# A change to a kernel

A Trainium2 kernel in raw Bass. Each change is traced through the code before it is run; then its result is given, and at the end why.

## The inputs

From the reference program:

~~~python
D_MODEL = 1024
BATCH = 1
SEQ = 256
DEPTH = 2
HEAD_DIM = 64
H_SB = 4
H_FOX = 4
H_MLA = 4
H_DIL = 4
N_HEADS_OUT = H_SB + H_FOX + H_MLA + H_DIL
D_MIX = N_HEADS_OUT * HEAD_DIM
Q_BLOCK = 128
ROPE_THETA = 10000.0
MLA_Q_LORA = 256
MLA_KV_LORA = 128
MLA_NOPE = 64
MLA_ROPE = 32
MLA_V = HEAD_DIM
DIL_BRANCHES = ((128, 1), (512, 4), (2048, 16))
N_BR = len(DIL_BRANCHES)
N_SB = 3 * H_SB * HEAD_DIM
N_FOX = 3 * H_FOX * HEAD_DIM + H_FOX
N_MLA = MLA_Q_LORA + MLA_KV_LORA + MLA_ROPE
N_DIL = 3 * N_BR * H_DIL * HEAD_DIM
N_IN = N_SB + N_FOX + N_MLA + N_DIL
N_GROUPS = 4
EXPERTS_PER_GROUP = 4
N_EXPERTS = N_GROUPS * EXPERTS_PER_GROUP
TOP_K = 2
D_EXPERT = 512
MOE_BLOCK = 256
LN_EPS = 1e-5
RMS_EPS = 1e-6
D_FF = ((8 * D_MODEL // 3 + 127) // 128) * 128
FFN_HALF = 0.5
N_SUB = 3
ML_HEADS = 4
ML_QK = D_MODEL // 2
ML_V = D_MODEL
ML_DK = ML_QK // ML_HEADS
ML_DV = ML_V // ML_HEADS
ML_CHUNK = 64
ML_IN = 2 * ML_QK + 2 * ML_V + 2 * ML_HEADS
MB_EXPAND = 2
MB_GROUPS = 4
def setup_inputs(seed=0):
    out = dict(first_inputs(seed))
    for name, value in second_inputs(seed + 1).items():
        if name != "x":
            out[name + "_2"] = value
    return out
def setup_inputs(seed=0):
    import zlib
    import numpy as np
    out = dict(_drawn_inputs(seed))
    spreads = {}
    factors = {'b_forget': 3.361,
     'g_cq': 7.152,
     'g_ckv': 5.346,
     'g_head': 4.293,
     'b_group': 8.0,
     'b_expert': 8.0,
     'mb_conv_b_2': 8.0,
     'mb_D_2': 3.714}
    for name, (base, spread) in spreads.items():
        noise = np.random.default_rng([zlib.crc32(name.encode()), seed]).standard_normal(out[name].shape)
        drawn = base * np.exp(spread * noise) if base else spread * noise
        out[name] = __import__('jax').numpy.asarray(drawn.astype(out[name].dtype))
    for name, factor in factors.items():
        out[name] = (out[name] * factor).astype(out[name].dtype)
    return out
~~~

## The kernel

This version passes the check below. Parts that the changes do not touch are left out, as marked.

~~~python
from contextlib import ExitStack, contextmanager
import numpy as np
import concourse.bass as bass
from concourse import mybir
F32 = mybir.dt.float32
F32R = mybir.dt.float32r
ALU = mybir.AluOpType
ACT = mybir.ActivationFunctionType
AX = mybir.AxisListType.X
P = 128
RAW = 3
SPLIT = 2
# ... lines 13 to 15 left out
class Tally:
    def __init__(self):
        self.count, self.around = 0, []
    def at(self, more=0, times=1, per=1):
        value = times * ((self.count + more) // per)
        for i, n in self.around:
            value = i * (n * times // per) + value
        return value
    def add(self, n=1):
        self.count += n
TALLIES = ("raw", "piece", "proj", "tr_act", "tr_dve", "turn", "row", "y", "mlp", "pe_step",
           "act_step", "dve_step", "head", "ada")
class Tallies:
    def __init__(self):
        self.raw, self.piece, self.proj = Tally(), Tally(), Tally()
        self.tr_act, self.tr_dve, self.turn, self.row = Tally(), Tally(), Tally(), Tally()
        self.y, self.mlp, self.head, self.ada = Tally(), Tally(), Tally(), Tally()
        self.pe_step, self.act_step, self.dve_step = Tally(), Tally(), Tally()
        self.all = (self.raw, self.piece, self.proj, self.tr_act, self.tr_dve, self.turn, self.row,
# ... lines 35 to 38 left out
    def add(self, **more):
        for name, n in more.items():
            self.all[TALLIES.index(name)].add(n)
    @contextmanager
    def loop(self, engine, n, per):
        before = self.counts()
# ... lines 45 to 88 left out
def build(nc, A, out):
    S, D = A["x"].shape[1:]
    L = A["w_in"].shape[0]
    NT = S // P
    KD = D // P
# ... lines 94 to 97 left out
    N_IN = A["w_in"].shape[2]
# ... lines 99 to 101 left out
    MB_DI, MB_G, MB_H = 2048, 4, 32
    ROWS = 19
    LN1G, LN1B, LN2G, LN2B, PRE, POST, ADAB = 0, 1, 2, 3, 4, 7, 10
    assert (S, D, L, NT) == (256, 1024, 2, 2)
    ctx = ExitStack()
    with ctx:
# ... lines 108 to 111 left out
        def at(name, shape, dtype, where):
            return nc.alloc_sbuf_tensor_at(name, shape, dtype, offset=where)
# ... lines 114 to 120 left out
        X = sb("X", [P, NT, D])
        Y = sb("Y", [P, NT, D])
        proj_all, proj_at = region("proj", NT * N_IN)
        feat_all, feat_at = region("feat", 28 * S)
        wide, wide_at = region("wide", 4096)
        heads_all, heads_at = region("heads", 6 * 384)
# ... lines 127 to 130 left out
        heads = heads_all[:, :].rearrange("p (b n) -> p b n", n=384)
# ... lines 132 to 151 left out
        ident = sb("ident", [P, P])
# ... lines 153 to 155 left out
        rows = sb("rows", [P, L, D])
        rowT = sb("rowT", [32, 2, S])
# ... lines 158 to 173 left out
        rs = sb("rs", [P, 3, 32])
# ... lines 175 to 180 left out
        ps = ctx.enter_context(nc.psum_tensor("ps", [P, 8, 512], F32))
        w_router = temp[:, 0:L * KD * 20].rearrange("p (l k n) -> p l k n", l=L, k=KD)
        heads_out = wide[:, 0:2048].rearrange("p (t h d) -> p t h d", t=NT, h=16)
        dil_out = wide[:, 2048:3584].rearrange("p (b t h d) -> p b t h d", b=3, t=NT, h=4)
# ... lines 185 to 202 left out
        row_ready = sem("row_ready")
        row_used = sem("row_used")
# ... lines 205 to 210 left out
        y_used = sem("y_used")
# ... lines 212 to 229 left out
        decay_row = sem("decay_row")
        decay_ready = sem("decay_ready")
# ... lines 232 to 282 left out
        def products_ready(eng, t, more=1):
            eng.wait_ge(piece_done, t.piece.at(more + SPLIT))
        KH = KD // 2
        x_lhs = lambda b, tt: (XTh[:, b, tt * P:(tt + 1) * P], XTl[:, b, tt * P:(tt + 1) * P])
        def project_sync(sp, t, w, c0, widths):
            for n in widths:
                for k0 in range(0, w.shape[0], KH * P):
                    load_piece(sp, t, blocks_of(w[k0:k0 + KH * P, c0:c0 + n]))
                c0 += n
# ... lines 292 to 310 left out
        def project_move(eng, t, split, tt, widths, take, depth=2):
# ... lines 312 to 326 left out
        def projected(eng, t):
            eng.wait_ge(proj_act, t.proj.at(1))
            eng.wait_ge(proj_dve, t.proj.at(1))
        def to_proj(eng, tt, c0, widths):
            starts = [c0 + sum(widths[:j]) for j in range(len(widths))]
# ... lines 332 to 337 left out
        def transpose_tensor(pe, t, groups):
            for g, blocks in enumerate(groups):
# ... lines 340 to 344 left out
                for n, c, src in blocks:
                    last = nc.tensor.transpose(ps[0:n, bank, c:c + src.shape[0]], src, ident[:, :])
# ... lines 347 to 352 left out
        def transposed_move_scalar(act, t, groups):
            for g, moves in enumerate(groups):
                if g % 2 == 0:
                    act.wait_ge(tr_to_act, t.tr_act.at(1))
                    for dst, n, c0, c1, scale in moves:
                        if scale is None:
                            last = nc.scalar.copy(dst, ps[0:n, 4, c0:c1])
                        else:
                            last = nc.scalar.activation(dst, ps[0:n, 4, c0:c1], ACT.Copy, scale=scale)
# ... lines 362 to 365 left out
        def transposed_move_vector(dve, t, groups):
            for g, moves in enumerate(groups):
                if g % 2 == 1:
                    dve.wait_ge(tr_to_dve, t.tr_dve.at(1))
                    for dst, n, c0, c1, scale in moves:
                        if scale is None:
                            last = nc.vector.tensor_copy(dst, ps[0:n, 5, c0:c1])
                        else:
                            last = nc.vector.tensor_scalar(dst, ps[0:n, 5, c0:c1], scale, None, ALU.mult)
# ... lines 375 to 405 left out
        def turn_tensor(pe, t, groups):
            for g, blocks in enumerate(groups):
                pe.wait_ge(turned_lo, t.turn.at(1))
                for c, src in blocks:
                    last = nc.tensor.transpose(ps[:, 4 + g % 2, c:c + P], src, ident[:, :])
# ... lines 411 to 413 left out
        def turn_scalar(act, t, groups):
            for g, moves in enumerate(groups):
                act.wait_ge(turned, t.turn.at(1))
                for high, low, c0, c1, scale in moves:
                    src = ps[:, 4 + g % 2, c0:c1]
# ... lines 419 to 424 left out
        def turn_vector(dve, t, groups):
            for g, moves in enumerate(groups):
                dve.wait_ge(turned_hi, t.turn.at(1))
                for high, low, c0, c1, scale in moves:
                    src = ps[:, 4 + g % 2, c0:c1]
# ... lines 430 to 436 left out
        def row_tensor(pe, t, layer, r):
            pe.wait_ge(row_used, t.row.at(1))
            pe.wait_ge(y_used, t.y.at(0, 2) + 2)
            for h in range(2):
                last = nc.tensor.matmul(ps[:, 6 + h, :],
                                        ident[:, r:r + 1].to_broadcast([P, P]),
                                        rows[:, layer, h * 512:(h + 1) * 512], start=True, stop=True)
            last.then_inc(row_ready, 1)
            t.add(row=1)
        ROW = ps[:, 6:8, :].rearrange("p b n -> p (b n)")
        def rsqrt_scalar(act, t, n):
            act.wait_ge(dve_did, t.dve_step.at())
            nc.scalar.activation(rs[:, 1, 0:n], rs[:, 0, 0:n], ACT.Ln)
            act.drain()
            nc.scalar.activation(rs[:, 2, 0:n], rs[:, 1, 0:n], ACT.Exp, scale=-0.5).then_inc(act_did, 1)
# ... lines 452 to 477 left out
        def layer_norm_vector(dve, t):
            dve.drain()
            for tt in range(NT):
                for h in range(2):
                    nc.vector.bn_stats(stats[:, tt, h, :], Y[:, tt, h * 512:(h + 1) * 512])
# ... lines 483 to 486 left out
            nc.vector.tensor_scalar(rs[:, 0, 0:NT], mv[:, :, 1], 1e-5, None, ALU.add).then_inc(dve_did, 1)
            t.add(dve_step=1, act_step=1)
            dve.wait_ge(act_did, t.act_step.at())
            for tt in range(NT):
                nc.vector.tensor_scalar(Y[:, tt, :], Y[:, tt, :], mv[:, tt, 0:1], rs[:, 2, tt:tt + 1],
                                        ALU.subtract, ALU.mult)
            dve.drain()
            dve.wait_ge(row_ready, t.row.at(1))
            for tt in range(NT):
                last = nc.vector.tensor_tensor(Y[:, tt, :], Y[:, tt, :], ROW, ALU.mult)
            last.then_inc(row_used, 1)
            dve.drain()
            dve.wait_ge(row_ready, t.row.at(2))
            for tt in range(NT):
                last = nc.vector.tensor_tensor(X[:, tt, :], Y[:, tt, :], ROW, ALU.add)
            last.then_inc(row_used, 1)
            t.add(row=2, dve_step=1)
            dve.drain().then_inc(dve_did, 1)
        def layer_norm_scalar(act, t):
            t.add(dve_step=1)
            rsqrt_scalar(act, t, NT)
            t.add(row=2, dve_step=1)
        def layer_norm_tensor(pe, t, layer, g):
            row_tensor(pe, t, layer, g)
            row_tensor(pe, t, layer, g + 1)
# ... lines 512 to 515 left out
        def up_sync(sp, t, w, n):
            if n == 512:
                load_piece(sp, t, blocks_of(w[0:KH * P, :]))
                load_piece(sp, t, blocks_of(w[KH * P:D, :]))
# ... lines 520 to 536 left out
        def mlp_turn_tensor(pe, t, n):
            pe.wait_ge(h_ready, t.mlp.at(2))
            pe.wait_ge(hT_ready, t.mlp.at(1))
            for b in range(n // P):
                for tt in range(NT):
                    c = (b % 2) * S + tt * P
                    last = nc.tensor.transpose(ps[:, 4 + b // 2, c:c + P],
                                               mlp_h[:, tt, b * P:(b + 1) * P], ident[:, :])
            last.then_inc(hT_psum, 1)
            t.add(mlp=1)
        def mlp_down_tensor(pe, t, n, ada=None):
            pe.wait_ge(hT_ready, t.mlp.at(1))
            for h in range(2):
                split_arrived(pe, t)
                wh, wl = parts(t, 512)
                for tt in range(NT):
                    pe.wait_ge(y_used, t.y.at(0, 2) + (tt + 1))
# ... lines 554 to 585 left out
        def y_vector(dve, t, h, weight, piece):
            for tt in range(NT):
# ... lines 588 to 591 left out
                yy = Y[:, tt, h * 512:(h + 1) * 512]
                nc.vector.scalar_tensor_tensor(yy, ps[:, 6 + tt, :], weight(tt), yy,
                                               ALU.mult, ALU.add).then_inc(y_used, 1)
            t.add(y=1)
        def ada_sync(sp, t, l, a, quarter):
            sp.wait_ge(h_ready, t.mlp.at(1))
            for j in range(3):
                sp.wait_ge(ada_read, t.ada.at(0, 3) + (j + 1))
                sp.dma_start(ada_ring[:, j, :].rearrange("p (k n) -> p k n", n=S),
                             blocks_of(A["ada_w_2"][l][:, bass.ds(a * D + quarter * 256 + 3 * j * D, 256)])
                             ).then_inc(ada_loaded[j], 16)
            t.add(ada=1)
        def ada_pool(pool, t, quarter):
            pool.wait_ge(ada_used, t.ada.at(1))
            for j in range(3):
# ... lines 607 to 609 left out
                nc.gpsimd.tensor_tensor(w, w, c_feat[:, :].unsqueeze(2).to_broadcast([P, KD, S]), ALU.mult)
# ... lines 611 to 624 left out
        def ada_rows_vector(dve, t, l, a, quarter):
            dve.wait_ge(ada_psum, t.ada.at(1))
            for j in range(3):
                row = rows[:, l, bass.ds(quarter * 256, 256)]
                last = nc.vector.scalar_tensor_tensor(
                    row, ps[:, 4 + j // 2, (j % 2) * S:(j % 2 + 1) * S],
                    ident[:, bass.ds(a + (ADAB + 3 * j), 1)], row, ALU.mult, ALU.add)
# ... lines 632 to 634 left out
        def stage_sync(sp, t, w1, w3, w2, n, ada=None):
# ... lines 636 to 640 left out
            load_piece(sp, t, blocks_of(w2[:, 512:D]))
# ... lines 642 to 658 left out
        def stage_vector(dve, t, weight, ada=None):
# ... lines 660 to 665 left out
            y_vector(dve, t, 0, weight, 5)
# ... lines 667 to 669 left out
            y_vector(dve, t, 1, weight, 6)
# ... lines 671 to 680 left out
        def mlp_sync(sp, t, n, rest, w1, w3, w2, w1r=None, w3r=None, w2r=None, ada=None):
# ... lines 682 to 693 left out
            if rest:
                stage_sync(sp, t, w1r, w3r, w2(n - 1), rest)
                load_piece(sp, t, blocks_of(w2r[:, 0:512]))
                load_piece(sp, t, blocks_of(w2r[:, 512:D]))
            else:
                load_piece(sp, t, blocks_of(w2(n - 1)[:, 0:512]))
                load_piece(sp, t, blocks_of(w2(n - 1)[:, 512:D]))
# ... lines 701 to 707 left out
        def mlp_tensor(pe, t, n, rest, ada=False):
            pe.wait_ge(row_used, t.row.at(1))
# ... lines 710 to 752 left out
        def mlp_vector(dve, t, n, rest, weight, ada=None):
# ... lines 754 to 761 left out
            if ada is not None:
                stage_vector(dve, t, weight(0))
                with ada_loop(dve, t, 3, 4) as (a, q):
                    stage_vector(dve, t, weight(a * 4 + q + 1), (ada, a, q))
                with t.loop(dve, n - 14, per_stage(False)) as i:
                    stage_vector(dve, t, weight(i + 13))
            else:
                with t.loop(dve, n - 1, per_stage(False)) as i:
                    stage_vector(dve, t, weight(i))
            if rest:
# ... lines 772 to 775 left out
                y_vector(dve, t, 0, weight(n - 1), 3)
                split_vector(dve, t, 1024)
                y_vector(dve, t, 1, weight(n - 1), 4)
# ... lines 779 to 783 left out
            last_weight = weight(n if rest else n - 1)
# ... lines 785 to 791 left out
        q_mla = heads[:, 0:2, :]
        k_mla = heads[:, 2:4, :]
# ... lines 794 to 820 left out
        def attention_prepare_tensor(pe, t):
            x_transpose_tensor(pe, t, X)
            project_tensor(pe, t, x_lhs, W_IN)
            projected(pe, t)
# ... lines 825 to 849 left out
        def attention_prepare_scalar(act, t, l):
            project_first(act, t, split_scalar, W_IN)
            turn_scalar(act, t, x_groups(X)[1])
# ... lines 853 to 855 left out
            projected(act, t)
# ... lines 857 to 895 left out
        def attention_prepare_vector(dve, t, l):
            project_first(dve, t, split_vector, W_IN)
            turn_vector(dve, t, x_groups(X)[1])
# ... lines 899 to 901 left out
            projected(dve, t)
# ... lines 903 to 905 left out
            nc.vector.tensor_tensor(u, proj[:, :, FOX + 768:FOX + 772],
                                    b_forget[:, l, :].unsqueeze(1).to_broadcast([P, NT, 4]), ALU.add)
# ... lines 908 to 913 left out
            nc.vector.tensor_scalar(rs[:, 0, 0:2], small[:, 7, 0:2], 1.0 / DQ, 1e-6, ALU.mult, ALU.add)
            nc.vector.tensor_scalar(rs[:, 0, 2:4], small[:, 7, 2:4], 1.0 / DKV, 1e-6, ALU.mult, ALU.add)
# ... lines 916 to 918 left out
            for i, (c, n) in enumerate(((CQ, DQ), (CKV, DKV))):
                for tt in range(NT):
                    nc.vector.tensor_scalar(proj[:, tt, c:c + n], proj[:, tt, c:c + n],
                                            rs[:, 2, 2 * i + tt:2 * i + tt + 1], None, ALU.mult)
# ... lines 923 to 927 left out
            nc.vector.tensor_scalar(rowT[0:4, 0, :], ps[0:4, 0, 0:S], 8.0, None, ALU.mult)
            nc.vector.tensor_scalar(rowT[0:4, 1, :], ps[0:4, 0, 0:S], -8.0, None, ALU.mult)
            v = proj[:, :, DIL:DIL + 1536].rearrange("p t (h d) -> p t h d", d=HD)
            for tt in range(NT):
                rotate(dve, v[:, tt, :, 0:32], v[:, tt, :, 32:64],
                       rope64[:, tt, 0:32].unsqueeze(1).to_broadcast([P, 24, 32]),
                       rope64[:, tt, 32:64].unsqueeze(1).to_broadcast([P, 24, 32]), [P, 24, 32])
# ... lines 935 to 941 left out
            projected(dve, t)
# ... lines 943 to 945 left out
            for tt in range(NT):
                qr = q_mla[:, tt, :].rearrange("p (h d) -> p h d", d=96)
                rotate(dve, qr[:, :, 64:80], qr[:, :, 80:96],
                       rope32[:, tt, 0:16].unsqueeze(1).to_broadcast([P, 4, 16]),
                       rope32[:, tt, 16:32].unsqueeze(1).to_broadcast([P, 4, 16]), [P, 4, 16])
                kc = k_mla[:, tt, :].rearrange("p (h d) -> p h d", d=96)
                nc.vector.tensor_copy(kc[:, :, 0:64], kv[:, tt, :].rearrange("p (h d) -> p h d", d=P)[:, :, 0:64])
                nc.vector.tensor_copy(kc[:, :, 64:96], kr[:, tt, :].unsqueeze(1).to_broadcast([P, 4, 32]))
# ... lines 954 to 959 left out
        sb_w = heads[:, 0:4, :]
# ... lines 961 to 1028 left out
        logits = lambda i: heads[:, i % 2, :]
        probs = lambda i: heads[:, 2 + i % 2, :]
        probsT = lambda i: heads[:, 4 + i % 2, :]
        def softmax_heads_tensor(pe, t):
            def scores(i):
# ... lines 1034 to 1038 left out
                for tt, (c0, nk) in enumerate(((0, P), (P, S))):
                    out = ps[:, i % 2, c0:c0 + nk]
                    last = nc.tensor.matmul(out, q[:, tt * P:(tt + 1) * P], k[:, 0:nk],
                                            start=True, stop=(f is None))
                    if f is not None:
                        pick = ident[0:4, f:f + 1]
                        nc.tensor.matmul(out, rowT[0:4, 0, tt * P:(tt + 1) * P],
                                         pick.to_broadcast([4, nk]), start=False, stop=False)
                        last = nc.tensor.matmul(out, pick.to_broadcast([4, P]), rowT[0:4, 1, 0:nk],
                                                start=False, stop=True)
                last.then_inc(scores_ready, 1)
            def turn(i):
# ... lines 1051 to 1053 left out
                for c in range(3):
                    last = nc.tensor.transpose(ps[:, 2 + i % 2, c * P:(c + 1) * P],
                                               probs(i)[:, c * P:(c + 1) * P], ident[:, :])
# ... lines 1057 to 1072 left out
        def softmax_heads_scalar(act, t):
            def exponentials(i):
# ... lines 1075 to 1077 left out
                for tt, (c0, c1) in enumerate(((0, P), (P, 384))):
                    last = nc.scalar.activation(probs(i)[:, c0:c1], logits(i)[:, c0:c1], ACT.Exp,
# ... lines 1080 to 1092 left out
        def softmax_heads_vector(dve, t):
            def mask(i):
# ... lines 1095 to 1100 left out
                for tt, (c0, c1) in enumerate(((0, P), (P, 384))):
                    last = nc.vector.tensor_reduce(nmax[:, i, tt:tt + 1], logits(i)[:, c0:c1], AX, ALU.max,
                                                   negate=True)
                last.then_inc(logits_ready, 1)
            def use(i):
# ... lines 1106 to 1108 left out
                nc.vector.tensor_tensor(HEADS[i]["out"], ps[:, 6 + i % 2, 0:2 * HD].rearrange("p (t d) -> p t d", t=NT),
                                        rden[:, i, :].unsqueeze(2).to_broadcast([P, NT, HD]),
# ... lines 1111 to 1121 left out
        def head_blocks(l):
            src = lambda b, tt: wide[:, tt * D + b * P:tt * D + (b + 1) * P]
# ... lines 1124 to 1130 left out
        def attention_finish_scalar(act, t, l):
# ... lines 1132 to 1138 left out
            nc.scalar.activation(temp[:, 0:2048], wide[:, 0:2048], ACT.Square).then_inc(act_did, 1)
# ... lines 1140 to 1143 left out
            def take(j, src):
                return nc.scalar.copy(Y[:, 0, j * 512:(j + 1) * 512], src)
            project_move(act, t, split_scalar, 0, OUT, take)
            mlp_first(act, t, split_scalar)
        def attention_finish_vector(dve, t, l):
# ... lines 1149 to 1158 left out
            nc.vector.tensor_tensor(lse[:, 0:3, :], lse[:, 0:3, :], m.unsqueeze(1).to_broadcast([P, 3, 8]),
# ... lines 1160 to 1167 left out
            nc.vector.tensor_tensor(lse[:, 0:3, :], lse[:, 0:3, :], total.unsqueeze(1).to_broadcast([P, 3, 8]),
                                    ALU.mult)
            dve.drain().then_inc(dve_did, 1)
            for b in range(3):
                w = lse3[:, b, :, :].rearrange("p h t -> p t h").unsqueeze(3).to_broadcast([P, NT, 4, HD])
# ... lines 1173 to 1182 left out
            nc.vector.tensor_scalar(rs[:, 0, 0:32], small[:, 7, 0:32], 1.0 / HD, 1e-6, ALU.mult,
                                    ALU.add).then_inc(dve_did, 1)
            dve.wait_ge(act_did, t.act_step.at(4))
            w3 = wide[:, 0:2048].rearrange("p (n d) -> p n d", d=HD)
            nc.vector.tensor_tensor(w3, w3, rs[:, 2, 0:32].unsqueeze(2).to_broadcast([P, 32, HD]), ALU.mult)
# ... lines 1188 to 1190 left out
            def take(j, src):
                s = slice(j * 512, (j + 1) * 512)
                return nc.vector.scalar_tensor_tensor(Y[:, 1, s], X[:, 1, s], ALPHA, src, ALU.mult, ALU.add)
            project_move(dve, t, split_vector, 1, OUT, take)
            projected(dve, t)
            nc.vector.scalar_tensor_tensor(Y[:, 0, :], X[:, 0, :], ALPHA, Y[:, 0, :], ALU.mult, ALU.add)
            mlp_first(dve, t, split_vector)
        def route_tensor(pe, t, l):
            x_transpose_tensor(pe, t, X)
# ... lines 1200 to 1206 left out
        def route_scalar(act, t):
            turn_scalar(act, t, x_groups(X)[1])
# ... lines 1209 to 1215 left out
        def route_vector(dve, t, l):
            turn_vector(dve, t, x_groups(X)[1])
# ... lines 1218 to 1225 left out
            wide_ = lambda a, n: a.to_broadcast([P, NT, n])
            ranks = lambda n: rank[:, 0:n].unsqueeze(1).to_broadcast([P, NT, n])
            TT, TS = nc.vector.tensor_tensor, nc.vector.tensor_scalar
            def choose(dst, values, best, n):
                TT(dst, values, wide_(best, n), ALU.is_ge)
                dve.drain()
                TT(dst, dst, ranks(n), ALU.mult)
# ... lines 1233 to 1235 left out
                TT(dst, dst, wide_(top, n), ALU.is_equal)
                dve.drain()
            dve.wait_ge(pe_did, t.pe_step.at(1))
            TT(lg, ps[:, 0:2, 0:20], b_router[:, l, :].unsqueeze(1).to_broadcast([P, NT, 20]), ALU.add)
# ... lines 1240 to 1243 left out
            TT(gexp, glog, wide_(first, 4), ALU.subtract).then_inc(dve_did, 1)
# ... lines 1245 to 1248 left out
            for tt in range(NT):
                e = elog[:, tt, :].rearrange("p (g e) -> p g e", e=4)
                TT(e, e, group[:, tt, :].unsqueeze(2).to_broadcast([P, 4, 4]), ALU.add)
# ... lines 1252 to 1260 left out
            TT(d, second, first, ALU.subtract).then_inc(dve_did, 1)
# ... lines 1262 to 1264 left out
            TT(first, first, gsum, ALU.mult)
# ... lines 1266 to 1268 left out
            TT(second, first, d, ALU.mult)
            dve.drain()
            TT(one, one, wide_(first, 16), ALU.mult)
            TT(other, other, wide_(second, 16), ALU.mult)
            dve.drain()
            TT(gate[:, :, :], one, other, ALU.add)
            TS(Y[:, :, :], X[:, :, :], ALPHA, None, ALU.mult)
# ... lines 1276 to 1298 left out
            layer_norm_scalar(act, t)
        def first_layer_vector(dve, t, l):
            attention_prepare_vector(dve, t, l)
            stick_vector(dve, t)
            softmax_heads_vector(dve, t)
            attention_finish_vector(dve, t, l)
            layer_norm_vector(dve, t)
            route_vector(dve, t, l)
            mlp_vector(dve, t, E, 0, lambda e: lambda tt: gate[:, tt, bass.ds(e, 1)], l)
            layer_norm_vector(dve, t)
        scale1 = temp[:, 0:D]
        flat = proj_all[:, :]
        post = flat[:, 2 * N_IN - D:2 * N_IN]
        def squares_scalar(act, t, buf):
            act.wait_ge(dve_did, t.dve_step.at())
            for tt in range(NT):
                nc.scalar.activation(temp[:, (1 + tt) * D:(2 + tt) * D], buf[:, tt, :], ACT.Square,
                                     accum_out=small[:, 7, tt:tt + 1])
            act.drain().then_inc(act_did, 1)
            t.add(act_step=1, dve_step=1)
            rsqrt_scalar(act, t, NT)
        def root_vector(dve, t, n, width, add=1e-6):
            t.add(act_step=1)
            dve.wait_ge(act_did, t.act_step.at())
            nc.vector.tensor_scalar(rs[:, 0, 0:n], small[:, 7, 0:n], 1.0 / width, add, ALU.mult,
# ... lines 1324 to 1332 stand in the diff
            squares_scalar(act, t, X)
# ... lines 1334 to 1358 stand in the diff
            first(dve, t, split_vector)
            turn_vector(dve, t, x_groups(Y)[1])
            if clear:
                nc.vector.memset(Y[:, :, :], 0.0)
                dve.drain()
        def after_tensor(pe, t):
            t.add(act_step=2, dve_step=3)
        def after_scalar(act, t):
# ... lines 1367 to 1382 stand in the diff
        def ffn_sync(sp, t, l, f):
            w1, w3, w2 = A["ffn_w1_2"][l, f], A["ffn_w3_2"][l, f], A["ffn_w2_2"][l, f]
            mlp_sync(sp, t, FULL, REST, lambda i: w1[:, bass.ds(i * 512, 512)],
                     lambda i: w3[:, bass.ds(i * 512, 512)], lambda i: w2[bass.ds(i * 512, 512), :],
                     w1[:, FULL * 512:DFF], w3[:, FULL * 512:DFF], w2[FULL * 512:DFF, :])
        one_weight = lambda i: lambda tt: 1.0
        ML_QK, ML_V = ML_HEADS * ML_DK, ML_HEADS * ML_DV
        ML_W = [512] * 6 + [8]
        ML_GATE = 2 * ML_QK + 2 * ML_V
        mlp_proj = flat[:, 0:NT * (ML_GATE + 8)].rearrange("p (t n) -> p t n", t=NT)
        gates_i, gates_f, F_tok, a_tok = (small[:, 8 + i, 0:8] for i in range(4))
        by_tile = lambda a: a.rearrange("p (t h) -> p t h", t=NT)
        ml_out = wide[:, 0:2 * D].rearrange("p (t n) -> p t n", t=NT)
        def to_buffer(buf, tt, widths):
            starts = [sum(widths[:j]) for j in range(len(widths))]
            def take(j, src):
                dst = buf[:, tt, starts[j]:starts[j] + widths[j]]
                return nc.scalar.copy(dst, src) if tt == 0 else nc.vector.tensor_copy(dst, src)
            return take
        def qk_blocks():
            src = lambda b, tt: mlp_proj[:, tt, b * P:(b + 1) * P]
            reads, _ = pairs(src, lambda b: feat[:, b, :], 8)
            return reads, [[(feat[:, b:b + 2, :].rearrange("p b s -> p (b s)"), P, 0, 2 * S, None)]
                           for b in range(0, 8, 2)]
        def ml_blocks():
# ... lines 1408 to 1412 left out
        def mlstm_tensor(pe, t):
            project_tensor(pe, t, x_lhs, ML_W)
            projected(pe, t)
# ... lines 1416 to 1418 left out
            for tt in range(NT):
                for st in range(NT):
                    last = nc.tensor.matmul(ps[:, 0, 4 * tt:4 * tt + 4], cum[:, st, tt * P:(tt + 1) * P],
                                            small[:, 6, 4 * st:4 * st + 4], start=(st == 0), stop=(st == NT - 1))
            last.then_inc(pe_did, 1)
            pe.wait_ge(dve_did, t.dve_step.at(3))
            for tt in range(NT):
                last = nc.tensor.transpose(ps[0:4, 1, tt * P:(tt + 1) * P], a_tok[:, 4 * tt:4 * tt + 4], ident[:, :])
# ... lines 1427 to 1429 left out
            for h in range(ML_HEADS):
                q, k = feat[:, h, :], feat[:, 4 + h, :]
                pick = ident[0:4, h:h + 1].to_broadcast([4, P])
                for tt, (c0, nk) in enumerate(((0, P), (P, S))):
                    nc.tensor.matmul(ps[:, 0, c0:c0 + nk], pick, rowT[0:4, 0, 0:nk], start=True, stop=True)
                    last = nc.tensor.matmul(ps[:, 1, c0:c0 + nk], q[:, tt * P:(tt + 1) * P], k[:, 0:nk],
# ... lines 1436 to 1438 left out
                for c in range(3):
                    last = nc.tensor.transpose(ps[:, 2, c * P:(c + 1) * P], heads[:, 2, c * P:(c + 1) * P],
                                               ident[:, :])
                last.then_inc(pe_did, 1)
                pe.wait_ge(act_did, t.act_step.at(2))
                pv_tensor(ps[:, 3, :], heads[:, 4, :],
# ... lines 1445 to 1452 left out
        def mlstm_scalar(act, t):
# ... lines 1454 to 1458 left out
            for h in range(ML_HEADS):
                act.wait_ge(dve_did, t.dve_step.at(1))
                for tt, (c0, c1) in enumerate(((0, P), (P, 384))):
                    nc.scalar.activation(heads[:, 1, c0:c1], heads[:, 0, c0:c1], ACT.Exp,
# ... lines 1463 to 1466 left out
                nc.scalar.copy(heads[:, 4, :], ps[:, 2, 0:384]).then_inc(act_did, 1)
                t.add(pe_step=3, act_step=2, dve_step=3)
            projected(act, t)
# ... lines 1470 to 1472 left out
            nc.scalar.activation(temp[:, 0:2 * D], wide[:, 0:2 * D], ACT.Square)
# ... lines 1474 to 1479 left out
            project_move(act, t, split_scalar, 0, OUT, lambda j, src: nc.scalar.copy(Y[:, 0, j * 512:(j + 1) * 512], src))
        def mlstm_vector(dve, t):
            project_move(dve, t, split_vector, 1, ML_W, to_buffer(mlp_proj, 1, ML_W))
            project_first(dve, t, split_vector, OUT)
            projected(dve, t)
            transposed_move_vector(dve, t, qk_blocks()[1])
            TT = nc.vector.tensor_tensor
            gates = mlp_proj[:, :, ML_GATE:ML_GATE + 8]
            for g, dst in ((0, gates_i), (1, gates_f)):
                TT(by_tile(dst), gates[:, :, 4 * g:4 * g + 4],
                   b_gate[:, 4 * g:4 * g + 4].unsqueeze(1).to_broadcast([P, NT, 4]), ALU.add)
# ... lines 1491 to 1499 left out
            TT(a_tok, gates_i, F_tok, ALU.subtract).then_inc(dve_did, 1)
            dve.wait_ge(pe_did, t.pe_step.at(2))
            nc.vector.tensor_copy(rowT[0:4, 0, :], ps[0:4, 1, 0:S]).then_inc(dve_did, 1)
            t.add(pe_step=2, dve_step=3)
            for h in range(ML_HEADS):
                dve.wait_ge(pe_did, t.pe_step.at(1))
                TT(heads[:, 0, :], ps[:, 0, 0:384], masks[:, 0, :], ALU.add)
                dve.drain()
                for tt, (c0, c1) in enumerate(((0, P), (P, 384))):
                    nc.vector.tensor_reduce(nmax[:, h, tt:tt + 1], heads[:, 0, c0:c1], AX, ALU.max, negate=True)
# ... lines 1510 to 1512 left out
                TT(den[:, h, :], nmax[:, h, :], by_tile(F_tok)[:, :, h], ALU.subtract)
                dve.drain().then_inc(dve_did, 1)
                dve.wait_ge(act_did, t.act_step.at(1))
                nc.vector.scalar_tensor_tensor(heads[:, 2, :], ps[:, 1, 0:384], ML_DK ** -0.5, heads[:, 1, :],
                                               ALU.mult, ALU.mult)
                dve.drain()
                for tt, (c0, c1) in enumerate(((0, P), (P, 384))):
                    nc.vector.tensor_reduce(den[:, h, tt:tt + 1], heads[:, 2, c0:c1], AX, ALU.add)
# ... lines 1521 to 1523 left out
                TT(den[:, h, :], den[:, h, :], rden[:, h, :], ALU.max)
# ... lines 1525 to 1536 left out
            nc.vector.tensor_reduce(small[:, 7, 0:8], temp[:, 0:2 * D].rearrange("p (n d) -> p n d", d=ML_DV),
                                    AX, ALU.add)
            dve.drain()
            nc.vector.tensor_scalar(rs[:, 0, 0:8], small[:, 7, 0:8], 1.0 / ML_DV, 1e-6, ALU.mult,
# ... lines 1541 to 1543 left out
            w3 = wide[:, 0:2 * D].rearrange("p (n d) -> p n d", d=ML_DV)
            TT(w3, w3, rs[:, 2, 0:8].unsqueeze(2).to_broadcast([P, 8, ML_DV]), ALU.mult)
            dve.drain().then_inc(dve_did, 1)
            t.add(act_step=1, dve_step=2)
            TT(ml_out, ml_out, mlp_proj[:, :, 2 * ML_QK + ML_V:ML_GATE], ALU.mult)
            dve.drain().then_inc(dve_did, 1)
            turn_vector(dve, t, ml_blocks()[1])
            project_move(dve, t, split_vector, 1, OUT, lambda j, src: nc.vector.tensor_copy(Y[:, 1, j * 512:(j + 1) * 512], src))
            projected(dve, t)
# ... lines 1553 to 1555 left out
        xs = wide[:, :].rearrange("p (t n) -> p t n", t=NT)
# ... lines 1557 to 1578 left out
        def mamba_tensor(pe, t):
            project_tensor(pe, t, x_lhs, Z_W)
            projected(pe, t)
# ... lines 1582 to 1589 left out
                        last = product(ps[:, j % 4, i * S:(i + 1) * S], (wh[:, b, s], wl[:, b, s]),
                                       (XTh[:, b, :], XTl[:, b, :]), start=(b == 0), stop=(b == KD - 1))
                last.then_inc(piece_done, 1)
                t.add(raw=1, piece=1)
            pe.wait_ge(conv_read, MB_CB)
            project_tensor(pe, t, x_lhs, [32])
            pe.wait_ge(conv_done, MB_CB)
            transpose_tensor(pe, t, xs_blocks()[0])
            transposed(pe, t)
            projected(pe, t)
            for g in range(MB_G):
                Bg, Cg = feat[:, 16 + g, :], feat[:, 20 + g, :]
                nc.tensor.matmul(ps[:, g, 0:S], Bg[:, 0:P], Cg, start=True, stop=True)
                last = nc.tensor.matmul(ps[:, g, S:384], Bg[:, P:S], Cg[:, P:S], start=True, stop=True)
            last.then_inc(pe_did, 1)
            pe.wait_ge(dve_did, t.dve_step.at(3))
            dA = tok32(dtA)
            for tt in range(NT):
                for st in range(NT):
                    nc.tensor.matmul(ps[:, 6, 32 * tt:32 * tt + 32], mid[:, st, tt * P:(tt + 1) * P],
                                     dA[:, st, :], start=(st == 0), stop=(st == NT - 1))
            for st in range(NT):
                last = nc.tensor.matmul(ps[0:32, 7, 0:S], dA[:, st, :], mid[:, st, :],
                                        start=(st == 0), stop=(st == NT - 1))
            last.then_inc(pe_did, 1)
# ... lines 1615 to 1636 stand in the diff
            turn_tensor(pe, t, mb_blocks()[0])
            m_lhs = lambda b, tt: (MTh[:, b, tt * P:(tt + 1) * P], MTl[:, b, tt * P:(tt + 1) * P])
            project_tensor(pe, t, m_lhs, OUT, depth=4)
        def mamba_scalar(act, t):
            project_move(act, t, split_scalar, 0, Z_W, to_buffer(mb_z, 0, Z_W))
            split_scalar(act, t)
            split_scalar(act, t)
            for j in range(MB_CB // 2):
                split_scalar(act, t, PIECE if j < MB_CB // 2 - 2 else KH * 32)
                for b in (2 * j, 2 * j + 1):
                    act.wait_ge(conv_read, b + 1)
                    nc.scalar.activation(feat[:, b, :], conv_acc[:, b % 6, :], ACT.Silu,
                                         bias=conv_b[:, b:b + 1]).then_inc(conv_done, 1)
                used(t)
            projected(act, t)
            nc.scalar.activation(mb_z, mb_z, ACT.Silu)
            project_move(act, t, split_scalar, 0, [32], lambda j, src: nc.scalar.copy(tok32(dt_tok)[:, 0, :], src))
            project_first(act, t, split_scalar, OUT)
            transposed_move_scalar(act, t, xs_blocks()[1])
            softplus_scalar(act, t, 64)
            act.drain()
            nc.scalar.activation(A_log, A_log, ACT.Exp).then_inc(act_did, 1)
            t.add(pe_step=2, act_step=1, dve_step=3)
            for h in range(MB_H):
                act.wait_ge(decay_ready, h + 1)
                if h >= 2:
                    act.wait_ge(weights_ready, h - 1)
                nc.scalar.activation(heads[:, 2 + h % 2, :], heads[:, h % 2, :], ACT.Exp).then_inc(decays, 1)
# ... lines 1665 to 1676 left out
            project_move(act, t, split_scalar, 0, OUT,
                         lambda j, src: nc.scalar.copy(Y[:, 0, j * 512:(j + 1) * 512], src), depth=4)
        def mamba_vector(dve, t):
            TT, STT = nc.vector.tensor_tensor, nc.vector.scalar_tensor_tensor
# ... lines 1681 to 1683 left out
            for j in range(MB_CB // 2):
                split_vector(dve, t, PIECE if j < MB_CB // 2 - 2 else KH * 32)
                products_ready(dve, t)
                for i in range(2):
# ... lines 1688 to 1693 left out
                    for d in (1, 2, 3):
                        dve.drain()
                        last = STT(acc[:, d:S], src[:, 0:S - d], conv_w[:, 3 - d, b:b + 1], acc[:, d:S],
                                   ALU.mult, ALU.add)
                    last.then_inc(conv_read, 1)
                used(t)
            project_move(dve, t, split_vector, 1, [32], lambda j, src: nc.vector.tensor_copy(tok32(dt_tok)[:, 1, :], src))
            projected(dve, t)
            project_first(dve, t, split_vector, OUT)
            transposed_move_vector(dve, t, xs_blocks()[1])
            TT(tok32(small[:, 0, :]), tok32(dt_tok), dt_bias.unsqueeze(1).to_broadcast([P, NT, 32]), ALU.add)
            dve.drain()
            softplus_vector(dve, t, 64)
            t.add(act_step=1)
            dve.wait_ge(act_did, t.act_step.at())
            nc.vector.tensor_copy(dt_tok, small[:, 5, :])
            STT(tok32(dtA), tok32(small[:, 5, :]), -1.0, A_log.unsqueeze(1).to_broadcast([P, NT, 32]),
                ALU.mult, ALU.mult).then_inc(dve_did, 1)
            dve.wait_ge(pe_did, t.pe_step.at(1))
            nc.vector.tensor_copy(bc, ps[:, 0:4, 0:384])
            dve.drain().then_inc(dve_did, 1)
            dve.wait_ge(pe_did, t.pe_step.at(2))
            nc.vector.tensor_copy(a_mid, ps[:, 6, 0:64])
            nc.vector.tensor_copy(rowT[0:32, 0, :], ps[0:32, 7, 0:S])
            dve.drain().then_inc(dve_did, 1)
            t.add(pe_step=2, dve_step=3)
            am, dts = tok32(a_mid), tok32(dt_tok)
            def exponent(h):
                dve.wait_ge(decay_row, h + 1)
# ... lines 1723 to 1729 stand in the diff
                dve.wait_ge(decays, h + 1)
                if h >= 2:
                    dve.wait_ge(state_out, h - 1)
                for st, (c0, c1) in enumerate(((0, S), (S, 384))):
                    last = STT(heads[:, 4 + h % 2, c0:c1], heads[:, 2 + h % 2, c0:c1], dts[:, st, h:h + 1],
                               bc[:, h // (MB_H // MB_G), c0:c1], ALU.mult, ALU.mult)
                last.then_inc(weights_ready, 1)
            def use(h):
                dve.wait_ge(state_out, h + 1)
                x = xs[:, :, h * HD:(h + 1) * HD]
                STT(x, x, D_skip[:, h:h + 1], ps[:, 6 + h % 2, 0:2 * HD].rearrange("p (t d) -> p t d", t=NT),
                    ALU.mult, ALU.add).then_inc(state_used, 1)
            exponent(0)
            for h in range(MB_H):
                if h + 1 < MB_H:
                    exponent(h + 1)
                weights(h)
                if h >= 1:
                    use(h - 1)
            use(MB_H - 1)
            dve.drain()
            TT(xs, xs, mb_z, ALU.mult)
            dve.drain().then_inc(dve_did, 1)
            t.add(act_step=1, dve_step=1)
            dve.wait_ge(act_did, t.act_step.at())
            nc.vector.tensor_scalar(rs[:, 0, 0:8], small[:, 7, 0:8], 1.0 / 512, 1e-6, ALU.mult,
# ... lines 1756 to 1758 left out
            w3 = wide[:, :].rearrange("p (n d) -> p n d", d=512)
            TT(w3, w3, rs[:, 2, 0:8].unsqueeze(2).to_broadcast([P, 8, 512]), ALU.mult)
# ... lines 1761 to 1764 left out
            project_move(dve, t, split_vector, 1, OUT,
                         lambda j, src: nc.vector.tensor_copy(Y[:, 1, j * 512:(j + 1) * 512], src), depth=4)
            projected(dve, t)
        def loads():
# ... lines 1769 to 1791 left out
            for i, n in enumerate(("ln1_g", "ln1_b", "ln2_g", "ln2_b")):
                out.append((rows[i:i + 1, :, :], a[n].unsqueeze(0)))
            for r, n in ((PRE, "norm_pre_2"), (POST, "norm_post_2")):
                out.append((rows[r:r + 3, :, :], a[n].rearrange("l s d -> s l d")))
            out.append((rows[ADAB:ADAB + 9, :, :], a["ada_b_2"].rearrange("l (r d) -> r l d", d=D)))
# ... lines 1797 to 1801 left out
        SECOND = [(l, s) for l in range(L) for s in range(3)]
# ... lines 1803 to 1807 left out
        def _(sp):
# ... lines 1809 to 1811 left out
            for l, s in SECOND:
# ... lines 1813 to 1819 left out
            sp.dma_start(out[0].rearrange("(t p) d -> p t d", p=P), X[:, :, :]).then_inc(stored, 16)
            sp.wait_ge(stored, 16)
        @block.gpsimd
        def _(pool):
            t = Tallies()
            nc.gpsimd.memset(rows[:, :, :], 0.0).then_inc(ones_set, 1)
# ... lines 1826 to 1841 left out
        def _(pe):
# ... lines 1843 to 1849 left out
            for l, s in SECOND:
# ... lines 1851 to 1860 left out
        def _(act):
            t = Tallies()
            act.dma_start(X[:, :, :], A["x"][0].rearrange("(t p) d -> p t d", p=P)).then_inc(x_loaded, 16)
            act.dma_start(ident[:, :], A["c_ident"]).then_inc(ident_loaded, 16)
# ... lines 1865 to 1868 left out
            act.wait_ge(c_loaded, 16)
            nc.scalar.activation(c_feat[:, :], c_feat[:, :], ACT.Silu)
            act.drain().then_inc(act_did, 1)
            t.add(act_step=1)
            with t.loop(act, L, LAYER) as l:
                first_layer_scalar(act, t, l)
            for l, s in SECOND:
                before_scalar(act, t, first_pieces(l, s))
                if s != 1:
                    mlp_scalar(act, t, FULL, REST)
                elif l == 0:
                    mlstm_scalar(act, t)
                else:
                    mamba_scalar(act, t)
                after_scalar(act, t)
            done["act"] = t.counts()
        @block.vector
        def _(dve):
            t = Tallies()
            for s, n in ((proj_dve, 1), (tr_dve, 1), (row_used, 1), (h_ready, 1), (hT_ready, 1),
                         (y_used, 2), (turned_lo, 2), (ada_used, 4), (raw_used, RAW)):
                dve.sem_inc(s, n)
            dve.wait_ge(x_loaded, 16)
            dve.drain().then_inc(dve_did, 1)
# ... lines 1893 to 1898 stand in the diff
                    mlp_vector(dve, t, FULL, REST, one_weight)
                elif l == 0:
# ... lines 1901 to 1907 stand in the diff
    return nc
def kernel(**inputs):
    import concourse.bacc as bacc
    from concourse.bass_utils import run_bass_kernel_spmd
    arrays = {name: np.ascontiguousarray(a) for name, a in inputs.items()}
    arrays.update(shape_constants(inputs["x"].shape[1]))
    nc = bacc.Bacc("TRN2", target_bir_lowering=False, num_devices=1)
    A = {name: nc.dram_tensor(f"in_{name}", a.shape, F32, kind="ExternalInput").ap()
         for name, a in arrays.items()}
    out = nc.dram_tensor("out", inputs["x"].shape, F32, kind="ExternalOutput").ap()
    build(nc, A, out)
    result = run_bass_kernel_spmd(nc, [{f"in_{name}": a for name, a in arrays.items()}], core_ids=[0])
    return result.results[0]["out"]
~~~

## The check

Each version is built for the chip and then run in the instruction-level simulator with its race detector on. The run must end, and the outputs must be finite and agree with the reference within bounds. A version can fail by a data race, a semaphore race, a deadlock, NaN or inf, wrong values, a read of memory that it has not written, or a refusal by the build. The simulator fills memory that was never written with NaN and refuses most reads of bytes that still belong to an earlier tile.

## Change 1, to the kernel above

~~~diff
--- before.py
+++ after.py
@@ -1324,9 +1324,22 @@
                                     ALU.add).then_inc(dve_did, 1)
             t.add(dve_step=1, act_step=1)
             dve.wait_ge(act_did, t.act_step.at())
+        BANKS = lambda k: ps[:, 2 * k:2 * k + 2, :].rearrange("p b n -> p (b n)")
+        SCALE, GAIN, GATE, POST_GAIN, SHIFT = (BANKS(k) for k in (0, 1, 3, 2, 0))
+        carried = wide[:, 0:NT * D].rearrange("p (t d) -> p t d", t=NT)
         def before_tensor(pe, t, l, s):
-            for r in (ADAB + 3 * s + 1, PRE + s, ADAB + 3 * s + 2, POST + s, ADAB + 3 * s):
-                row_tensor(pe, t, l, r)
+            projected(pe, t)
+            pe.wait_ge(row_used, t.row.at(1))
+            for k, r in ((0, ADAB + 3 * s + 1), (1, PRE + s), (3, ADAB + 3 * s + 2), (2, POST + s), (0, ADAB + 3 * s)):
+                if k == 3:
+                    pe.wait_ge(y_used, t.y.at(0, 2) + 2)
+                if r == ADAB + 3 * s:
+                    pe.wait_ge(row_used, t.row.at(-1))
+                for h in range(2):
+                    last = nc.tensor.matmul(ps[:, 2 * k + h, :], ident[:, r:r + 1].to_broadcast([P, P]),
+                                            rows[:, l, h * 512:(h + 1) * 512], start=True, stop=True)
+                last.then_inc(row_ready, 1)
+                t.add(row=1)
             t.add(act_step=2, dve_step=2)
             x_transpose_tensor(pe, t, Y)
         def before_scalar(act, t, first):
@@ -1334,25 +1347,23 @@
             first(act, t, split_scalar)
             t.add(dve_step=1, row=5)
             turn_scalar(act, t, x_groups(Y)[1])
+        def scale_vector(dve, t):
+            dve.wait_ge(row_ready, t.row.at(2))
+            nc.vector.scalar_tensor_tensor(scale1, SCALE, 1.0, GAIN, ALU.add, ALU.mult).then_inc(row_used, 2)
+            t.add(row=2)
+            dve.drain()
         def before_vector(dve, t, weight, clear, first):
             STT, TT = nc.vector.scalar_tensor_tensor, nc.vector.tensor_tensor
-            def take_row(ins):
-                dve.wait_ge(row_ready, t.row.at(1))
-                ins().then_inc(row_used, 1)
-                t.add(row=1)
-                dve.drain()
-            take_row(lambda: nc.vector.tensor_scalar(scale1, ROW, 1.0, None, ALU.add))
-            take_row(lambda: TT(scale1, scale1, ROW, ALU.mult))
-            take_row(lambda: nc.vector.tensor_scalar(post, ROW, weight, None, ALU.mult))
-            take_row(lambda: TT(post, post, ROW, ALU.mult))
+            for tt in range(NT):
+                TT(carried[:, tt, :], X[:, tt, :], scale1, ALU.mult)
+            dve.wait_ge(row_ready, t.row.at(2))
+            STT(post, GATE, weight, POST_GAIN, ALU.mult, ALU.mult).then_inc(row_used, 2)
+            t.add(row=2)
+            dve.drain()
             root_vector(dve, t, NT, D)
-            dve.drain()
-            for tt in range(NT):
-                STT(Y[:, tt, :], X[:, tt, :], rs[:, 2, tt:tt + 1], scale1, ALU.mult, ALU.mult)
-            dve.drain()
             dve.wait_ge(row_ready, t.row.at(1))
             for tt in range(NT):
-                last = TT(Y[:, tt, :], Y[:, tt, :], ROW, ALU.add)
+                last = STT(Y[:, tt, :], carried[:, tt, :], rs[:, 2, tt:tt + 1], SHIFT, ALU.mult, ALU.add)
             last.then_inc(row_used, 1)
             dve.drain().then_inc(dve_did, 1)
             t.add(dve_step=1, row=1)
@@ -1367,16 +1378,18 @@
             t.add(dve_step=1)
             squares_scalar(act, t, Y)
             t.add(dve_step=1)
-        def after_vector(dve, t):
+        def after_vector(dve, t, more):
             dve.drain().then_inc(dve_did, 1)
             t.add(dve_step=1)
+            for tt in range(NT):
+                nc.vector.tensor_tensor(carried[:, tt, :], Y[:, tt, :], post, ALU.mult)
+            if more:
+                scale_vector(dve, t)
+            dve.drain()
             root_vector(dve, t, NT, D)
             for tt in range(NT):
-                nc.vector.scalar_tensor_tensor(Y[:, tt, :], Y[:, tt, :], rs[:, 2, tt:tt + 1], post,
-                                               ALU.mult, ALU.mult)
-            dve.drain()
-            for tt in range(NT):
-                nc.vector.tensor_tensor(X[:, tt, :], X[:, tt, :], Y[:, tt, :], ALU.add)
+                nc.vector.scalar_tensor_tensor(X[:, tt, :], carried[:, tt, :], rs[:, 2, tt:tt + 1], X[:, tt, :],
+                                               ALU.mult, ALU.add)
             dve.drain().then_inc(dve_did, 1)
             t.add(dve_step=1)
         FULL, REST = DFF // 512, DFF % 512
@@ -1615,22 +1628,21 @@
             pe.wait_ge(dve_did, t.dve_step.at(4))
             t.add(pe_step=2, act_step=2, dve_step=4)
             def row(h):
-                if h >= 2:
-                    pe.wait_ge(decay_ready, h - 1)
-                nc.tensor.matmul(ps[:, h % 2, 0:S], ident[0:32, h:h + 1].to_broadcast([32, P]),
-                                 rowT[0:32, 0, :], start=True, stop=True)
-                nc.tensor.matmul(ps[:, h % 2, S:384], ident[0:32, h:h + 1].to_broadcast([32, P]),
-                                 rowT[0:32, 0, P:S], start=True, stop=True).then_inc(decay_row, 1)
+                if h >= 4:
+                    pe.wait_ge(decay_ready, h - 3)
+                nc.tensor.matmul(ps[:, h % 4, 0:S], ident[0:32, h:h + 1].to_broadcast([32, P]),
+                                 rowT[0:32, 0, :], start=True, stop=True).then_inc(decay_row, 1)
             def output(h):
                 pe.wait_ge(weights_ready, h + 1)
                 if h >= 2:
                     pe.wait_ge(state_used, h - 1)
                 pv_tensor(ps[:, 6 + h % 2, 0:2 * HD], heads[:, 4 + h % 2, :],
                           lambda tt: xs[:, tt, h * HD:(h + 1) * HD]).then_inc(state_out, 1)
-            row(0)
+            for h in range(3):
+                row(h)
             for h in range(MB_H):
-                if h + 1 < MB_H:
-                    row(h + 1)
+                if h + 3 < MB_H:
+                    row(h + 3)
                 output(h)
             t.add(act_step=3, dve_step=4)
             pe.wait_ge(dve_did, t.dve_step.at())
@@ -1723,7 +1735,7 @@
                 if h >= 2:
                     dve.wait_ge(decays, h - 1)
                 for st, (c0, c1) in enumerate(((0, S), (S, 384))):
-                    last = STT(heads[:, h % 2, c0:c1], ps[:, h % 2, c0:c1], am[:, st, h:h + 1],
+                    last = STT(heads[:, h % 2, c0:c1], ps[:, h % 4, st * P:S], am[:, st, h:h + 1],
                                masks[:, 5, c0:c1], ALU.subtract, ALU.add)
                 last.then_inc(decay_ready, 1)
             def weights(h):
@@ -1893,6 +1905,7 @@
             t.add(dve_step=1, act_step=1)
             with t.loop(dve, L, LAYER) as l:
                 first_layer_vector(dve, t, l)
+            scale_vector(dve, t)
             for l, s in SECOND:
                 before_vector(dve, t, 0.5 if s != 1 else 1.0, s != 1, first_pieces(l, s))
                 if s != 1:
@@ -1901,7 +1914,7 @@
                     mlstm_vector(dve, t)
                 else:
                     mamba_vector(dve, t)
-                after_vector(dve, t)
+                after_vector(dve, t, (l, s) != SECOND[-1])
             done["dve"] = t.counts()
         assert done["pe"] == done["act"] == done["dve"], done
         assert done["dve"][TALLIES.index("dve_step")] == END_STEPS, done
~~~

### Trace

1. Hunks in order.
- `BANKS(k)` names bank pairs: SCALE and SHIFT are banks 0-1, GAIN 2-3, POST_GAIN 4-5 and GATE 6-7. `carried` is `wide[:, 0:2048]`.
- `before_tensor` writes five rows into these pairs, with waits on `proj_*`, `row_used` and `y_used`.
- `scale_vector` is new and makes `scale1` in one instruction. `before_vector` makes `post` in one instruction and `Y` from `carried`.
- `after_vector` forms `Y*post` in `carried`, optionally calls `scale_vector`, then adds into `X`.
- The Mamba `row(h)` uses four banks with one matmul instead of two. `exponent` reads `h % 4` at `st * P:S`.
- `scale_vector` is called once after the layer loop, then after every subblock except the last.

2. Row counts. Let R rows precede a block. With the initial increment, all consumed means `row_used` = R+1.
- The PE waits `t.row.at(1)` = R+1.
- It then issues SCALE, GAIN, GATE and POST_GAIN, so the tally is R+4.
- SHIFT waits `t.row.at(-1)` = R+3, which is reached by the `+2` of `scale_vector`. That is exactly the consumption of banks 0-1 and 2-3.
- The `post` instruction gives R+5 and SHIFT gives R+6. The next block starts at R+5 and waits R+6.
- `before_scalar` still adds five rows. Vector adds 2+2+1. After the last block `more` is false, so six `scale_vector` calls match six `before_tensor` calls. The tallies agree.

3. Ready side. `scale_vector` waits R+2, `before_vector` waits R+4, then R+5. The PE needs only `row_used` R+3 for SHIFT, so SHIFT can raise `row_ready` to R+5 before `post` is formed. This is harmless, since all increments come from one in-order PE queue and GATE and POST_GAIN precede SHIFT. Can this deadlock? SCALE and GAIN wait for no part of `after_vector` that follows `scale_vector`, so no cycle appears.

4. Could the new rows overwrite live PSUM?
- Banks 6-7: `pe.wait_ge(y_used, t.y.at(0, 2) + 2)` precedes the first GATE matmul, and the earlier ROW users are covered by R+1.
- Banks 4-5 held MLP transposes, whose readers signal `hT_ready`. `mlp_down_tensor` waits for it before its products.
- Banks 0-3 held projection or up products. `projected(pe, t)` covers the former, and the printed `pe.wait_ge(h_ready, t.mlp.at(2))` in `mlp_turn_tensor` orders the latter.
- The next transposes go to banks 4-5, but `x_transpose_tensor(pe, t, Y)` needs the completed `Y`, which Vector forms after reading POST_GAIN. The transpose body is left out; the tally adds two dve steps before it.

5. `carried` and `scale1`. In `after_vector`, ScalarE squares `Y` into `temp[:, D:3D]` while Vector reads `Y` and writes `temp[:, 0:D]` and `wide`. The two reads of `Y` do not conflict, and the `temp` ranges are 0..1023 and 1024..3071. Each `carried` write is followed by a drain before its STT reader, and the removed drains belonged to removed intermediate passes. In `before_vector`, `post` follows the `carried` writes and `dve.drain()` comes after it, before `root_vector`. Before block 0, `scale1` is written after the last layer norm, so the router weights in `temp` have been consumed. For the Mamba block, `xs` spans `wide`, but `projected(dve, t)` ends that block and its turns have been read. Whether another tile aliases `wide` during the prefetch splits rests on left-out lines.

6. Arithmetic. Before: `((X*(1+scale)*gain) * rstd) + shift` is the old product reordered. After: `Y*post*rstd + X` matches too. The reuse of `Y` by `clear` follows the turn. `post` stays in `flat` as before.

7. Mamba rows. The prologue gives heads 0, 1, 2 banks 0, 1, 2. At h=0, `row(3)` takes head 3, bank 3, without a wait beyond four: the condition `h >= 4` is false. At h=1, `row(4)` waits `decay_ready` 1, so head 0 has left bank 0. At h=16, `row(19)` waits 16, so head 15 has left bank 3. At h=28, `row(31)` waits 28, so head 27 has left bank 3. The last issued row is 31. The earlier occupants of banks 0-3 went to `bc` before the third dve step, and `pe.wait_ge(dve_did, t.dve_step.at(4))` precedes the prologue.

8. Mamba widths. For `st=0` the read is 0:256 into 0:256. For `st=1` it is 128:256, width 128, into 256:384. The dropped second matmul held `rowT[0:32, 0, P:S]`, the same columns. Values are unchanged, and the state banks 6 and 7 are disjoint.

9. Operand legality of the fused Vector instructions. `scalar_tensor_tensor(scale1, SCALE, 1.0, GAIN, ALU.add, ALU.mult)` takes in0 = `ps` banks 0-1 and in1 = `ps` banks 2-3. Both are tensor inputs, not pointer scalars. The Trainium skill's PSUM page allows a VectorE instruction at most one tensor input from PSUM, and states that a second one is read as zeros without an error. The old code had `tensor_scalar(scale1, ROW, ...)` and then `TT(scale1, scale1, ROW, ...)`, one PSUM input each. SHIFT, in its STT, has `carried` in SBUF as in0 and is legal.

10. Effect of the pair. `scale1 = (scale + 1) * 0 = 0`, so `carried` is 0 and `Y` becomes only `shift`. `STT(post, GATE, weight, POST_GAIN, ALU.mult, ALU.mult)` likewise yields `post = 0`. In `after_vector`, `Y*0*rstd` adds nothing to `X`, so all six subblocks of the second part vanish. The result is finite and far from the reference. A builder check on the operands could refuse the same lines earlier; the Trainium skill describes no such refusal for this form.

11. Weighing. The semaphore counts, bank reuse and Mamba ring close. The two fused instructions with two PSUM tensor inputs fail on every schedule under the stated hardware rule. The forecast is wrong values, with a build refusal as the nearest alternative, and a pass if the simulator does not follow that rule.

Verdict before the run: it gives wrong values (chance of passing: 36 in 100).

### Result

The version was refused by the build.

~~~text
AssertionError: scalar_tensor_tensor: in0 and in1 cannot both be in PSUM; an instruction reads at most one non-scalar input from PSUM (copy one to SBUF first)
  line 1931, in kernel: build(nc, A, out)
  line 1897, in build: @block.vector
  line 1908, in _: scale_vector(dve, t)
  line 1352, in scale_vector: nc.vector.scalar_tensor_tensor(scale1, SCALE, 1.0, GAIN, ALU.add, ALU.mult).then_inc(row_used, 2)
~~~

## Trying a fix

Steps 9 and 10 found it: the refused in0 and in1 are SCALE and GAIN, and the `post` line repeats the slip with GATE and POST_GAIN. Each needs two drained passes, one PSUM input apiece, still totalling two `row_used` increments.

~~~diff
--- before.py
+++ after.py
@@ -1350,5 +1350,7 @@
         def scale_vector(dve, t):
             dve.wait_ge(row_ready, t.row.at(2))
-            nc.vector.scalar_tensor_tensor(scale1, SCALE, 1.0, GAIN, ALU.add, ALU.mult).then_inc(row_used, 2)
+            nc.vector.tensor_scalar(scale1, SCALE, 1.0, None, ALU.add).then_inc(row_used, 1)
+            dve.drain()
+            nc.vector.tensor_tensor(scale1, scale1, GAIN, ALU.mult).then_inc(row_used, 1)
             t.add(row=2)
             dve.drain()
@@ -1358,5 +1360,7 @@
                 TT(carried[:, tt, :], X[:, tt, :], scale1, ALU.mult)
             dve.wait_ge(row_ready, t.row.at(2))
-            STT(post, GATE, weight, POST_GAIN, ALU.mult, ALU.mult).then_inc(row_used, 2)
+            nc.vector.tensor_scalar(post, GATE, weight, None, ALU.mult).then_inc(row_used, 1)
+            dve.drain()
+            TT(post, post, POST_GAIN, ALU.mult).then_inc(row_used, 1)
             t.add(row=2)
             dve.drain()
~~~

Each patched instruction reads one PSUM tensor, and a drain separates the two passes over `scale1` and `post`. Two increments of one keep the totals that `t.row.at(-1)` and the next block's `t.row.at(1)` wait for. No memory or bank is added. The remaining risk is a fault the refusal hid, chiefly an alias of `wide` under `carried` or a bank handover in left-out lines; a pass is likelier. Chance of passing: 77 in 100.

The patched version passed the check.

The pass confirms the cause: with one PSUM input per instruction, the build, the row counts and the results held. The patch cures the fault for the check, and both places of the slip are mended. It gives up the single-instruction form of `scale1` and `post`; `carried`, the separate banks and the four-bank Mamba rows stay, though no run tested them alone. The patched version was not run on a chip.

## Why change 1 failed

The rule that decides the case is that a VectorE instruction takes at most one tensor input from PSUM; the Trainium skill's PSUM page gives it, and the builder asserts it when the instruction is created. `BANKS(k)` returns views of `ps`, so the fault is fixed before any data moves. Before the change, each `take_row` instruction read one `ROW`, and its other operand was a constant or lay in SBUF.

On a chip. The build refuses this version, so no program exists and nothing reaches a chip.

The trace in hindsight. Step 9 found the cause and quoted the right line, and step 10 named its twin. The error lies in step 10 where it says that the result is finite and far from the reference, since there was no result, and in step 11 and the verdict, which put wrong values first and a build refusal second. Both operands are fixed views of `ps`, so their memory space is known when the instruction is built, and a builder can test a static operand rule of this kind before anything runs. The printed code could show the violation with certainty; that the builder asserts it is known from the message.

The zero-valued `scale1` and `post` of step 10 therefore describe no run of this version. For banks 4-5, step 4 named only the MLP transposes as earlier occupants, not the turns of the mLSTM and Mamba blocks, and step 5 left possible aliasing of `wide` open. The patched version keeps those parts of the change, and its run met no fault there. Step 11 named no second fault, and the run showed none.

To carry over. When a change adds or rewrites a Vector instruction, count its non-scalar PSUM inputs; a pointer scalar does not count. Two of them, visible in fixed views, call for a build refusal as the first forecast.
